# A change to a kernel

A Trainium2 kernel in raw Bass. Each change is traced through the code before it is run; then its result is given, and at the end why.

## The inputs

From the reference program:

~~~python
D_MODEL = 1024
BATCH = 1
SEQ = 128
DEPTH = 1
DEC_BATCH = 1
DEC_SEQ = 512
PAST_LEN = 128
GRID_W = 64
N_DIFF_HEADS = 4
DIFF_HEAD_DIM = 64
ATT_WIDTH = N_DIFF_HEADS * 2 * DIFF_HEAD_DIM
N_FOURIER_GROUPS = 4
FOURIER_GROUP_DIM = 128
FOURIER_WIDTH = N_FOURIER_GROUPS * FOURIER_GROUP_DIM
MIX_WIDTH = ATT_WIDTH + FOURIER_WIDTH
IN_WIDTH = 3 * ATT_WIDTH + FOURIER_WIDTH
ROPE_BASE = 10000.0
Q_BLOCK = 128
N_PEER_HEADS = 8
PEER_KEY_DIM = 256
N_KEYS = 128
N_EXPERTS = N_KEYS * N_KEYS
PEER_TOPK = 16
TOKEN_BLOCK = 128
EPS = 1e-6
kernel_name = "hybrid_diffattn_fnet_peer_dit_step"
_drawn_inputs = setup_inputs
def setup_inputs(seed: int = 0) -> dict:
    key = jax.random.key(seed)
    ks = jax.random.split(key, 24)
    f32 = jnp.float32
    nrm = lambda k, shp, sc: jax.random.normal(k, shp, f32) * sc
    D = D_MODEL
    cshape = (DEC_BATCH, DEPTH, PAST_LEN, N_DIFF_HEADS, 2 * DIFF_HEAD_DIM)
    return {
        "x_prompt": nrm(ks[0], (BATCH, SEQ, D), 1.0),
        "x_sample": nrm(ks[1], (DEC_BATCH, DEC_SEQ, D), 1.0),
        "cache_k": nrm(ks[2], cshape, 1.0),
        "cache_v": nrm(ks[3], cshape, 1.0),
        "c": nrm(ks[4], (DEC_BATCH, D), 1.0),
        "c_ctx": nrm(ks[5], (D,), 1.0),
        "w_mod": nrm(ks[6], (DEPTH, D, 6 * D), D ** -0.5),
        "b_mod": nrm(ks[7], (DEPTH, 6 * D), 0.01),
        "norm1_g": 1.0 + nrm(ks[8], (DEPTH, D), 0.05),
        "w_in": nrm(ks[9], (DEPTH, D, IN_WIDTH), D ** -0.5),
        "lam_q1": nrm(ks[10], (DEPTH, DIFF_HEAD_DIM), 0.1),
        "lam_k1": nrm(ks[11], (DEPTH, DIFF_HEAD_DIM), 0.1),
        "lam_q2": nrm(ks[12], (DEPTH, DIFF_HEAD_DIM), 0.1),
        "lam_k2": nrm(ks[13], (DEPTH, DIFF_HEAD_DIM), 0.1),
        "subln_g": 1.0 + nrm(ks[14], (DEPTH, 2 * DIFF_HEAD_DIM), 0.05),
        "w_fourier": nrm(ks[15], (DEPTH, N_FOURIER_GROUPS, FOURIER_GROUP_DIM, FOURIER_GROUP_DIM), FOURIER_GROUP_DIM ** -0.5),
        "w_out": nrm(ks[16], (DEPTH, MIX_WIDTH, D), MIX_WIDTH ** -0.5),
        "norm2_g": 1.0 + nrm(ks[17], (DEPTH, D), 0.05),
        "w_query": nrm(ks[18], (DEPTH, D, N_PEER_HEADS * PEER_KEY_DIM), D ** -0.5),
        "sub_keys": nrm(ks[19], (DEPTH, N_PEER_HEADS, 2, N_KEYS, PEER_KEY_DIM // 2), (PEER_KEY_DIM // 2) ** -0.5),
        "expert_u": nrm(ks[20], (DEPTH, N_EXPERTS, D), D ** -0.5),
        "expert_v": nrm(ks[21], (DEPTH, N_EXPERTS, D), 0.5),
        "final_g": 1.0 + nrm(ks[22], (D,), 0.05),
    }
def setup_inputs(seed=0):
    import zlib
    import numpy as np
    out = dict(_drawn_inputs(seed))
    spreads = {}
    factors = {'lam_q1': 5.712}
    for name, (base, spread) in spreads.items():
        noise = np.random.default_rng([zlib.crc32(name.encode()), seed]).standard_normal(out[name].shape)
        drawn = base * np.exp(spread * noise) if base else spread * noise
        out[name] = __import__('jax').numpy.asarray(drawn.astype(out[name].dtype))
    for name, factor in factors.items():
        out[name] = (out[name] * factor).astype(out[name].dtype)
    return out
~~~

## The kernel

This version passes the check below. Parts that the changes do not touch are left out, as marked.

~~~python
import math
from contextlib import ExitStack
import numpy as np
import concourse.bass as bass
from concourse import mybir
ds = bass.ds
P = 128
D = 1024
KD = D // P
NBLK = 5
NSMP = 4
H = 4
DH = 64
NC = 512
MOD_CH = 12
IN_CH = 4
OUT_CH = 2
KEYS_S = 640
PH = 8
TOPK = 16
NKEY = 128
SLOTS = PH * TOPK
LAM_INIT = 0.8 - 0.6 * math.exp(-0.3 * 0)
EPS = 1e-6
NEG = -3.0e38
WRING = 3
NB1 = NKEY
GRP = 4
NGRP = NB1 // GRP
TS = NSMP * P
ROWS = 8
RR = 4
ORDER = (1, 2, 3, 4, 0)
QUAD = 4
QUADS = P // QUAD
PARTS = 8
PART = QUADS // PARTS
LR, RR1 = 4, 3
def _phase1_jobs():
    jobs = [(("mod", j), "act") for j in range(MOD_CH)]
    jobs.append((("keyT", "cache"), "act"))
    jobs += [(("hT", b, half), "act") for b in range(NBLK) for half in range(2)]
    for c in ("k", "q"):
        for b in range(NBLK):
# ... lines 45 to 57 left out
def _phase2_jobs():
    jobs = []
    for b in range(NBLK):
        jobs += [(("merge", b, half), "dve") for half in range(2)]
    for b in range(NBLK):
        jobs += [(("h2T", b, half), "act") for half in range(2)]
    def query(b, g):
        return [(("query", b, g), "act"), (("score", b, g), "dve")]
# ... lines 66 to 73 left out
class Banks:
    def __init__(self, jobs, nbanks):
        self.pos = {name: n for n, (name, _) in enumerate(jobs)}
        self.who = [w for _, w in jobs]
        self.nbanks = nbanks
        self.total = len(jobs)
    def emptied(self, n):
        return self.who[n], sum(w == self.who[n] for w in self.who[:n + 1])
    def count(self, who):
        return sum(w == who for w in self.who)
def program(nc, xall, condT, w_mod, b_mod, norm1_g, w_in, lam4, subln_g, w_fourier, w_out, norm2_g,
# ... lines 85 to 87 left out
    ALU, ACT, AX = mybir.AluOpType, mybir.ActivationFunctionType, mybir.AxisListType
    B1, B2 = Banks(_phase1_jobs(), 8), Banks(_phase2_jobs(), 4)
    ctx = ExitStack()
    with ctx:
        def sb(name, shape, dt=f32):
            return ctx.enter_context(nc.sbuf_tensor(name, shape, dt))
        def sem(name):
            return ctx.enter_context(nc.semaphore(name))
# ... lines 96 to 115 left out
        ARENA = 51200
        arena = sb("arena", [P, WO])
        with nc.sbuf_tensor("arena_w", [P, ARENA - WO], f32) as arena_w:
            pass
        def cutout(lo, n, rows=slice(0, P)):
            return arena[rows, lo:lo + n] if lo < WO else arena_w[rows, lo - WO:lo - WO + n]
        X = cutout(XO, 5120).rearrange("p (b d) -> p b d", b=NBLK)
        F = cutout(XO, 2560).rearrange("p (b n) -> p b n", b=NBLK)
# ... lines 124 to 128 left out
        HT = cutout(BO, 5120).rearrange("p (k t) -> p k t", k=KD)
        chunk = cutout(WO, WRING * KD * NC).rearrange("p (r k n) -> p r k n", r=WRING, k=KD)
        H1 = cutout(WO + WRING * KD * NC, 5120).rearrange("p (b d) -> p b d", b=NBLK)
        H2 = [cutout(BO, D)] + [cutout(WO + (MOD_CH + IN_CH) % WRING * KD * NC + b * D, D) for b in range(NSMP)]
        mixT = cutout(WO + WRING * KD * NC, 5120).rearrange("p (k t) -> p k t", k=KD)
        G2 = cutout(G2O, 2048).rearrange("p (c d) -> p c d", c=2)
        M = cutout(MO, 6144).rearrange("p (c w d) -> p c w d", c=2, w=3)
# ... lines 136 to 140 left out
        keys = cutout(BO + 3072, 2048).rearrange("p (g n) -> p g n", g=16)
        gbuf = cutout(WO, NKEY * P).rearrange("p (i t) -> p i t", i=NKEY)
        lhs1 = [cutout(lo + w * 512, 512).rearrange("p (t n) -> p t n", t=QUAD)
                for lo in (WO + 16384, MO + 5120) for w in range(2)]
# ... lines 145 to 157 left out
        posb = cutout(XO + 4992, 128).bitcast(u32).rearrange("p (h j) -> p h j", h=PH)
        acc = cutout(XO, 4096).rearrange("p (b d) -> p b d", b=NSMP)
        acc0 = cutout(XO + 4096, 1024)
        XF = cutout(MO, 5120).rearrange("p (b d) -> p b d", b=NBLK)
# ... lines 162 to 179 left out
        V = creg[:, 5632:8704].rearrange("p (b n) -> p b n", b=6)
        WtT = creg[:, 8704:9984].rearrange("p (r s n) -> p r s n", r=2, s=5)
        ropet = creg[:, 9984:11008].rearrange("p (w n) -> p w n", w=2)
        heads = creg[:, 11008:12032].rearrange("p (r n) -> p r n", r=2)
        ropec = creg[:, 12032:12544].rearrange("p (w b e) -> p w b e", w=2, b=NSMP)
        ktc = creg[:, 13312:13824]
        att = creg[:, 12544:13056]
        squares = creg[:, 9984:10496]
        fold = creg[:, 13824:14848].rearrange("p (m g n) -> p m g n", m=2, g=4)
        wf = creg[:, 14848:15360].rearrange("p (g n) -> p g n", g=4)
        x1_d = nc.dram_tensor("x1_scratch", (NBLK * P, D), f32, kind="Internal").ap()
        gates_d = nc.dram_tensor("gates_scratch", (NB1, P, TS), f32, kind="Internal").ap()
        ps = ctx.enter_context(nc.psum_tensor("ps", [P, 8, NC], f32))
        s_x = sem("s_x"); s_cond = sem("s_cond"); s_const = sem("s_const"); s_bmod = sem("s_bmod")
        s_gbc = sem("s_gbc"); s_kc = sem("s_kc"); s_vc = sem("s_vc"); s_rope = sem("s_rope")
        s_dft = sem("s_dft"); s_wf = sem("s_wf"); s_wq = sem("s_wq"); s_keys = sem("s_keys"); s_fing = sem("s_fing")
        s_chunk = [sem(f"s_chunk{i}") for i in range(WRING)]
        s_chunk_used = sem("s_chunk_used")
        s_xr = [sem(f"s_xr{b}") for b in range(NBLK)]
        s_out = sem("s_out")
        s_set = sem("s_set"); s_exps = sem("s_exps"); s_sil = sem("s_sil")
        s_lamsum = sem("s_lamsum"); s_lamexp = sem("s_lamexp"); s_lam = sem("s_lam")
        s_fill1 = sem("s_fill1"); s_act1 = sem("s_act1"); s_dve1 = sem("s_dve1")
        s_rows = sem("s_rows"); s_bc = sem("s_bc")
        s_sq1 = sem("s_sq1"); s_var1 = sem("s_var1"); s_rstd1 = sem("s_rstd1"); s_h1 = sem("s_h1"); s_mod2 = sem("s_mod2")
        s_head = sem("s_head")
        s_scores = sem("s_scores"); s_amax = sem("s_amax"); s_exp = sem("s_exp"); s_w = sem("s_w")
        s_wT = sem("s_wT"); s_wTc = sem("s_wTc"); s_pv = sem("s_pv"); s_praw = sem("s_praw"); s_asq = sem("s_asq"); s_avar = sem("s_avar")
        s_arstd = sem("s_arstd"); s_att = sem("s_att"); s_attT = sem("s_attT"); s_mix = sem("s_mix")
        s_fill2 = sem("s_fill2"); s_act2 = sem("s_act2"); s_dve2 = sem("s_dve2")
        s_x1 = sem("s_x1"); s_sq2 = sem("s_sq2"); s_var2 = sem("s_var2"); s_rstd2 = sem("s_rstd2"); s_h2 = sem("s_h2")
        s_top = sem("s_top"); s_gexp = sem("s_gexp"); s_idx = sem("s_idx"); s_gate = sem("s_gate")
        s_staged = sem("s_staged"); s_ix = sem("s_ix")
        s_spill = sem("s_spill"); s_xf = sem("s_xf"); s_wq7 = sem("s_wq7")
        s_sel = sem("s_sel"); s_selT = sem("s_selT"); s_diff = sem("s_diff"); s_dsq = sem("s_dsq"); s_lhs1 = sem("s_lhs1"); s_rhs1 = sem("s_rhs1")
        s_gq = sem("s_gq"); s_gev = sem("s_gev"); s_gout = sem("s_gout")
        s_hThi = sem("s_hThi"); s_hTlo = sem("s_hTlo"); s_acc0 = sem("s_acc0")
        s_uin = [sem(f"s_uin{i}") for i in range(2)]
        s_vin = [sem(f"s_vin{i}") for i in range(2)]
        s_gin = [sem(f"s_gin{i}") for i in range(4)]
        s_uhi = sem("s_uhi"); s_ulo = sem("s_ulo"); s_vhi = sem("s_vhi"); s_vlo = sem("s_vlo")
        s_a = sem("s_a"); s_ge = sem("s_ge"); s_c = sem("s_c"); s_chi = sem("s_chi"); s_clo = sem("s_clo")
        s_vb = sem("s_vb"); s_flush = sem("s_flush")
        s_row = [sem(f"s_row{i}") for i in range(RR)]
        s_used = sem("s_used"); s_gelu = sem("s_gelu"); s_coef = sem("s_coef")
        s_x2 = sem("s_x2"); s_sq3 = sem("s_sq3"); s_var3 = sem("s_var3"); s_rstd3 = sem("s_rstd3"); s_y = sem("s_y")
        s_step = sem("s_step"); s_accfree = sem("s_accfree"); s_setp = sem("s_setp")
        DFT_C = MOD_CH + IN_CH
        OUT_C = DFT_C + 1
        CHUNKS = OUT_C + OUT_CH
        IN_ORDER = {"k": 0, "q": 1, "v": 2, "f": 3}
        IN_COL = {"q": 0, "k": 1, "v": 2, "f": 3}
        w_mod_v = w_mod.rearrange("(k p) n -> p k n", p=P)
        w_in_v = w_in.rearrange("(k p) n -> p k n", p=P)
        w_out_v = w_out.rearrange("(k p) n -> p k n", p=P)
        dftS = chunk[:, DFT_C % WRING].rearrange("p (m s) n -> p m s n", m=2)
        w_query_v = w_query.rearrange("(k p) n -> p k n", p=P)
        UNITS = [(b, h) for b in range(NBLK) for h in range(H)]
        def seq(u):
            return 1 if u[0] else 0
        block = ctx.enter_context(nc.Block())
        @block.sync
        def _(sp):
            for i in range(CHUNKS):
                if i == 1:
                    sp.dma_start(X, xall.rearrange("(b p) d -> p b d", p=P)).then_inc(s_x, 16)
                if i >= WRING:
                    sp.wait_ge(s_chunk_used, i - WRING + 1)
                if i < MOD_CH:
                    src = w_mod_v[:, :, i * NC:(i + 1) * NC]
                elif i < DFT_C:
                    c = [IN_COL[x] for x in ("k", "q", "v", "f")][i - MOD_CH]
                    src = w_in_v[:, :, c * NC:(c + 1) * NC]
                elif i == DFT_C:
                    src = dft_seq_d
                else:
                    c = i - OUT_C
                    src = w_out_v[:, :, c * NC:(c + 1) * NC]
                sp.dma_start(chunk[:, i % WRING], src).then_inc(s_chunk[i % WRING], 16)
                if i == DFT_C - 1:
                    sp.wait_ge(s_h1, NBLK)
                    sp.dma_start(dftC, dft_ch_d).then_inc(s_dft, 16)
                    sp.dma_start(wf, w_fourier).then_inc(s_dft, 16)
            sp.wait_ge(s_wT, len(UNITS))
            for b in range(NBLK):
                sp.dma_start(X[:, b], xall[b * P:(b + 1) * P, :]).then_inc(s_xr[b], 16)
            sp.wait_ge(s_mix, NBLK)
            sp.wait_ge(s_out, 32)
            sp.dma_start(wq, w_query_v[:, 0:7, :]).then_inc(s_wq, 16)
            sp.dma_start(wq7, w_query_v[:, 7, :]).then_inc(s_wq7, 16)
            sp.dma_start(keys, keysT).then_inc(s_keys, 16)
            for b in range(NBLK):
                sp.wait_ge(s_x1, 2 * (b + 1))
                sp.dma_start(x1_d[b * P:(b + 1) * P, :], X[:, b]).then_inc(s_spill, 16)
            def load_u(n, r):
                sp.dma_start(U_in[:, r], expert_uT[ds(n, 1)].rearrange("a p k n -> (a p) k n") if not isinstance(n, int)
                             else expert_uT[n]).then_inc(s_uin[r], 16)
            def load_v(n, r):
                sp.dma_start(V_in[:, r], expert_v[ds(n * P, P), :] if not isinstance(n, int)
                             else expert_v[n * P:(n + 1) * P, :]).then_inc(s_vin[r], 16)
            def load_gates(n, j):
                sp.dma_start(gate_in[:, j], gates_d[ds(n, 1)].rearrange("a p t -> (a p) t") if not isinstance(n, int)
                             else gates_d[n]).then_inc(s_gin[j], 16)
            for b in range(1, NBLK):
                if b == NBLK - 1:
                    sp.wait_ge(s_fill2, B2.total)
                    for j in range(2):
                        load_u(j, j)
                sp.wait_ge(s_gev, QUADS * b)
                sp.dma_start(gates_d[:, :, (b - 1) * P:b * P].rearrange("i p t -> p i t"), gbuf).then_inc(s_gout, 16)
            sp.wait_ge(s_gout, 16 * NSMP)
            for j in range(2):
                load_v(j, j)
                load_gates(j, j)
            for j in range(2, GRP):
                sp.wait_ge(s_ulo, j - 1)
                load_u(j, j % 2)
                sp.wait_ge(s_vlo, j - 1)
                load_v(j, j % 2)
                load_gates(j, j)
            with sp.Fori(1, NGRP) as i:
                for j in range(GRP):
                    n = i * GRP + j
                    sp.wait_ge(s_ulo, n - 1)
                    load_u(n, j % 2)
                    sp.wait_ge(s_vlo, n - 1)
                    load_v(n, j % 2)
                    sp.wait_ge(s_c, n - 3)
                    load_gates(n, j)
            sp.dma_start(fing, final_g.unsqueeze(0).broadcast_to([P, D])).then_inc(s_fing, 16)
            sp.wait_ge(s_hTlo, 1)
            sp.dma_start(XF, x1_d.rearrange("(b p) d -> p b d", p=P)).then_inc(s_xf, 16)
            for b in range(NBLK):
                sp.wait_ge(s_y, b + 1)
                sp.dma_start(y[b * P:(b + 1) * P, :], XF[:, b]).then_inc(s_out, 16)
            sp.wait_ge(s_out, 16 * (NBLK + 2))
        @block.gpsimd
        def _(pool):
            pool.iota(iota[:, :], pattern=[[1, NKEY]], base=0, channel_multiplier=0,
                      allow_small_or_imprecise_dtypes=True).then_inc(s_setp, 1)
            pool.memset(powe[:, :], -0.5).then_inc(s_setp, 1)
            pool.wait_ge(s_setp, 2)
            def spread_mod(j):
                pool.wait_ge(s_rows, j + 1)
                part, half = j // 2, j % 2
                cols = slice(half * NC, (half + 1) * NC)
                for c in range(2):
                    if part < 2:
                        dst = M1[:, c, 1 - part, cols]
                    else:
                        dst = G2[:, c, cols] if part == 5 else M[:, c, {2: G1, 3: SH2, 4: SC2}[part], cols]
                    pool.partition_broadcast(dst, rows[32 * c:32 * c + 1, j % 2, :], P).then_inc(s_bc, 1)
            for j in range(4):
# ... lines 333 to 346 left out
            for b in range(1, NBLK):
                pool.wait_ge(s_selT, b)
                for p in range(QUADS):
                    q = (b - 1) * QUADS + p
                    if q >= LR:
                        pool.wait_ge(s_gq, q - LR + 1)
                    pool.tensor_tensor(lhs1[q % LR], iota[:, :].unsqueeze(1).broadcast_to([P, QUAD, NKEY]),
                                       selT[:, b % 2, 1, p * QUAD:(p + 1) * QUAD].unsqueeze(2).broadcast_to([P, QUAD, NKEY]),
# ... lines 355 to 370 left out
            pool.wait_ge(s_idx, 1)
            pool.wait_ge(s_fill2, B2.total)
            for t in range(ROWS // 2):
                fetch(expert_u, 0, t, t < 2, 0)
# ... lines 375 to 384 left out
        def _(act):
# ... lines 386 to 394 left out
            def emptied1():
                return s_act1
# ... lines 397 to 406 left out
            def bank1(*name):
                i = B1.pos[name]
                act.wait_ge(s_fill1, i + 1)
                return ps[:, i % 8, :]
# ... lines 411 to 417 left out
            def heads_out(name, dst):
                act.activation(dst, bank1(*name).rearrange("p (h t) -> p h t", h=H), ACT.Copy,
                               scale=DH ** -0.5 if name[1] == "q" else 1.0).then_inc(s_act1, 1)
# ... lines 421 to 426 left out
            for b in range(NBLK):
                for half in range(2):
                    src = bank1("hT", b, half).rearrange("p (k t) -> p k t", k=4)
                    act.copy(HT[:, 4 * half:4 * half + 4, b * P:(b + 1) * P], src).then_inc(s_act1, 1)
            for ci, c in enumerate(("k", "q")):
                for b in range(NBLK):
# ... lines 433 to 456 left out
            def mix_out(u):
                s, g = u
                src = bank1("fmix", s, g)
                if s == 0:
                    act.copy(mixT[:, 4 + g, 0:P], src[:, 0:P]).then_inc(s_act1, 1)
                else:
                    act.copy(mixT[:, 4 + g, P:NBLK * P], src).then_inc(s_act1, 1)
# ... lines 464 to 470 left out
            def keys_of(b):
                return P if b == 0 else KEYS_S // 2
            def exps(i):
                b, h = UNITS[i]
                for m in range(2):
                    act.wait_ge(s_amax, 2 * i + m + 1)
                    if i >= 2:
                        act.wait_ge(s_w, i - 1)
                    n_ = keys_of(b)
                    z_ = 1 if b == 0 else 2
                    dst = probs[:, i % 2, m, 0:z_ * n_].rearrange("p (z n) -> p z n", n=n_)
                    act.activation(dst, ps[:, 2 * m:2 * m + z_, 0:n_], ACT.Exp, bias=amax[:, i % 2, m:m + 1],
                                   accum_out=asum[:, i % 2, m:m + 1]).then_inc(s_exp, 1)
            def weights_out(i):
                b, h = UNITS[i]
                act.wait_ge(s_wT, i + 1)
                if i >= 2:
                    act.wait_ge(s_pv, i - 1)
                if b == 0:
                    act.copy(WtT[:, i % 2, 0, :], ps[:, 4, 0:P]).then_inc(s_wTc, 1)
                else:
                    act.copy(WtT[:, i % 2, 0:4, :], ps[:, 4, :].rearrange("p (s n) -> p s n", s=4))
                    act.copy(WtT[:, i % 2, 4, :], ps[:, 5, 0:P]).then_inc(s_wTc, 1)
            def att_squares(b):
                act.wait_ge(s_pv, H * (b + 1))
                if b:
                    act.wait_ge(s_attT, b)
                act.copy(att, ps[:, 6, :]).then_inc(s_praw, 1)
                act.wait_ge(s_praw, b + 1)
                for h in range(H):
                    ins = act.activation(squares[:, h * P:(h + 1) * P], att[:, h * P:(h + 1) * P], ACT.Square,
                                         accum_out=ss4[:, 0, h:h + 1])
                ins.then_inc(s_asq, 1)
            def att_out(b):
                act.wait_ge(s_attT, b + 1)
                act.activation(mixT[:, 0:4, b * P:(b + 1) * P], ps[:, 7, :].rearrange("p (h t) -> p h t", h=H),
                               ACT.Copy, scale=lam[:, 7:8]).then_inc(s_mix, 1)
            act.wait_ge(s_lam, 1)
            exps(0)
            for i in range(len(UNITS) + 3):
                if i + 1 < len(UNITS):
                    exps(i + 1)
                if i < len(UNITS):
                    weights_out(i)
                if i % H == 0 and i:
                    att_squares(i // H - 1)
                if i % H == 2 and i > H:
                    att_out(i // H - 1)
            for b in range(NBLK):
                act.wait_ge(s_x1, 2 * (b + 1))
                act.activation(H2[b], X[:, b], ACT.Square, accum_out=ss[:, b:b + 1]).then_inc(s_sq2, 1)
            def bank2(*name):
                i = B2.pos[name]
                act.wait_ge(s_fill2, i + 1)
                return ps[:, i % 4, :]
            act.wait_ge(s_h2, NBLK)
            for b in range(NBLK):
                for half in range(2):
                    src = bank2("h2T", b, half).rearrange("p (k t) -> p k t", k=4)
                    act.copy(h2T[:, 4 * half:4 * half + 4, b * P:(b + 1) * P], src).then_inc(s_act2, 1)
            def one_hot(q):
                act.wait_ge(s_diff, q + 1)
                act.activation(lhs1[q % LR], lhs1[q % LR], ACT.Square).then_inc(s_dsq, 1)
                act.wait_ge(s_dsq, q + 1)
                act.activation(lhs1[q % LR], lhs1[q % LR], ACT.Relu, bias=1.0, scale=-1.0).then_inc(s_lhs1, 1)
            def dense_gates(b, part):
                for p in range(part * PART, (part + 1) * PART):
                    q = (b - 1) * QUADS + p
                    act.wait_ge(s_gq, q + 1)
                    act.copy(gbuf[:, :, p * QUAD:(p + 1) * QUAD],
                             ps[:, 4 + q % 4, :].rearrange("p (t n) -> p n t", t=QUAD)).then_inc(s_gev, 1)
                    if p + LR - 1 < QUADS:
                        one_hot(q + LR - 1)
            def query_out(b, g):
                act.copy(qTq, bank2("query", b, g).rearrange("p (g t) -> p g t", g=4)).then_inc(s_act2, 1)
            def sel_out(b):
                act.copy(selT[:, b % 2], bank2("selT", b)[:, 0:3 * P].rearrange("p (w t) -> p w t", w=3)).then_inc(s_act2, 1)
                act.wait_ge(s_act2, B2.emptied(B2.pos[("selT", b)])[1])
                act.nop().then_inc(s_selT, 1)
                for p in range(LR - 1):
                    one_hot((b - 1) * QUADS + p)
            act.wait_ge(s_spill, 16 * NBLK)
            query_out(ORDER[0], 0)
            query_out(ORDER[0], 1)
            for n, b in enumerate(ORDER):
                if n:
                    sel_out(n)
                if n >= 2:
                    act.wait_ge(s_gout, 16 * (n - 1))
                ahead = [(b, 2), (b, 3)] + ([(ORDER[n + 1], 0), (ORDER[n + 1], 1)] if n + 1 < NBLK else [])
                for part in range(PARTS):
                    if part % 2 and part // 2 < len(ahead):
                        query_out(*ahead[part // 2])
                    if part == PARTS - 3 and n + 1 == NBLK:
                        act.wait_ge(s_fill2, B2.total)
                        act.copy(hT_hi[:, :, :], h2T[:, :, P:]).then_inc(s_hThi, 1)
                    if part == PARTS - 2:
                        act.wait_ge(s_top, n + 1)
                        act.activation(top[:, :, :], top[:, :, :], ACT.Exp).then_inc(s_gexp, 1)
                    if n:
                        dense_gates(n, part)
            def split_u(n, r, k, first):
                act.wait_ge(s_uin[r], k)
                if not first:
                    act.wait_ge(s_a, n - 1)
                act.copy(U_hi[:, r], U_in[:, r]).then_inc(s_uhi, 1)
            def experts(i, first, last):
                for j in range(GRP):
                    n = i * GRP + j
                    if not (last and j == GRP - 1):
                        split_u(n + 1, (j + 1) % 2, 16 * (i * 2 + (j + 1) // 2 + 1), first and j == 0)
                    act.wait_ge(s_vin[j % 2], 16 * (i * 2 + j // 2 + 1))
                    if not first:
                        act.wait_ge(s_vb, 8 * i)
                    act.copy(V_hi[:, j], V_in[:, j % 2]).then_inc(s_vhi, 1)
                    act.wait_ge(s_a, n + 1)
                    if not (first and j < 2):
                        act.wait_ge(s_clo, n - 1)
                    act.activation(act_t[:, j % 2], ps[:, j % 2, :], ACT.Gelu).then_inc(s_ge, 1)
                    act.wait_ge(s_c, n + 1)
                    act.copy(C_hi[:, j], act_t[:, j % 2]).then_inc(s_chi, 1)
            split_u(0, 0, 16, True)
            experts(0, True, False)
            with act.Fori(1, NGRP // 2) as i:
                experts(i, False, False)
            act.wait_ge(s_used, SLOTS)
            act.activation(dots[:, :], dots[:, :], ACT.Gelu).then_inc(s_gelu, 1)
            with act.Fori(NGRP // 2, NGRP - 1) as i:
                experts(i, False, False)
            experts(NGRP - 1, False, True)
            for b in range(NBLK):
                act.wait_ge(s_x2, b + 1)
                act.activation(acc0 if b == 0 else acc[:, b - 1], XF[:, b], ACT.Square, accum_out=ss[:, b:b + 1]).then_inc(s_sq3, 1)
        @block.vector
        def _(dve):
            steps = [0]
            def link(ins):
                steps[0] += 1
                ins.then_inc(s_step, 1)
                dve.wait_ge(s_step, steps[0])
# ... lines 611 to 644 left out
            def bank1(*name):
                i = B1.pos[name]
                dve.wait_ge(s_fill1, i + 1)
                return ps[:, i % 8, :]
            def rope(c, b, count):
# ... lines 650 to 658 left out
                zs = z.rearrange("p (g w e) -> p g w e", g=16, w=2)
                t0 = ropet[:, 0, :].rearrange("p (g e) -> p g e", g=8)
                t1 = ropet[:, 1, :].rearrange("p (g u w e) -> p g u w e", g=8, u=2, w=2)
                zu = z.rearrange("p (g u w e) -> p g u w e", g=8, u=2, w=2)
                cos = ropec[:, 0, b - 1, :].unsqueeze(1).broadcast_to([P, 8, DH])
                sin = ropec[:, 1, b - 1, :].rearrange("p (u w e) -> p u w e", u=2, w=2)
                dve.tensor_tensor(t0, zg, cos, ALU.mult)
                for w in range(2):
                    sw = sin[:, :, w, :].unsqueeze(1).broadcast_to([P, 8, 2, 16])
# ... lines 668 to 674 left out
            for c in ("k", "q"):
                for b in range(1, NBLK):
                    if b == 2 and c == "k":
                        dve.wait_ge(s_out, 16)
                    rope(c, b, count)
# ... lines 680 to 689 left out
            def neg_max(i):
                b, h = UNITS[i]
                z_, n_ = (1, P) if b == 0 else (2, KEYS_S // 2)
                for m in range(2):
                    dve.wait_ge(s_scores, 2 * i + m + 1)
                    if i >= 2:
                        dve.wait_ge(s_exp, 2 * (i - 2) + m + 1)
                    dve.tensor_reduce(amax[:, i % 2, m:m + 1], ps[:, 2 * m:2 * m + z_, 0:n_], AX.XY, ALU.max,
                                      negate=True).then_inc(s_amax, 1)
            def combine(i):
                b, h = UNITS[i]
                n_ = P if b == 0 else KEYS_S
                dve.wait_ge(s_exp, 2 * i + 2)
                link(dve.reciprocal(asum[:, i % 2, :], asum[:, i % 2, :]))
                dve.tensor_tensor(asum[:, i % 2, 1:2], asum[:, i % 2, 1:2], lam[:, 5:6], ALU.mult)
                if i >= 2:
                    dve.wait_ge(s_wT, i - 1)
                link(dve.tensor_scalar(Wt[:, i % 2, 0:n_], probs[:, i % 2, 0, 0:n_], asum[:, i % 2, 0:1], None, ALU.mult))
                dve.scalar_tensor_tensor(out=Wt[:, i % 2, 0:n_], in0=probs[:, i % 2, 1, 0:n_], scalar=asum[:, i % 2, 1:2],
                                         in1=Wt[:, i % 2, 0:n_], op0=ALU.mult, op1=ALU.add).then_inc(s_w, 1)
            def att_var(b):
                dve.wait_ge(s_asq, b + 1)
                dve.tensor_scalar(ss4[:, 0, :], ss4[:, 0, :], 1.0 / P, EPS, ALU.mult, ALU.add).then_inc(s_avar, 1)
            def att_norm(b):
                dve.wait_ge(s_arstd, b + 1)
                a = att.rearrange("p (h e) -> p h e", h=H)
                dve.tensor_tensor(a, a, ss4[:, 1, :].unsqueeze(2).broadcast_to([P, H, P]), ALU.mult).then_inc(s_att, 1)
            neg_max(0)
            for i in range(len(UNITS) + 2):
                if i < len(UNITS):
                    combine(i)
                if i % H == 1 and i > H:
                    att_var(i // H - 1)
                if i + 1 < len(UNITS):
                    neg_max(i + 1)
                if i % H == 1 and i > H:
                    att_norm(i // H - 1)
            def bank2(*name):
                i = B2.pos[name]
                dve.wait_ge(s_fill2, i + 1)
                return ps[:, i % 4, :]
            def make_h2(b):
                c = min(b, 1)
                dve.wait_ge(s_sq2, b + 1)
                dve.tensor_scalar(ss[:, b:b + 1], ss[:, b:b + 1], 1.0 / D, EPS, ALU.mult, ALU.add).then_inc(s_var2, 1)
                dve.wait_ge(s_rstd2, b + 1)
                link(dve.scalar_tensor_tensor(out=H2[b], in0=X[:, b], scalar=rstd[:, b:b + 1],
                                              in1=M[:, c, SC2, :], op0=ALU.mult, op1=ALU.mult))
                dve.tensor_tensor(H2[b], H2[b], M[:, c, SH2, :], ALU.add).then_inc(s_h2, 1)
            for b in range(NBLK):
                c = min(b, 1)
                dve.wait_ge(s_xr[b], 16)
                for half in range(2):
                    cols = slice(half * NC, (half + 1) * NC)
                    src = bank2("merge", b, half)
                    dve.tensor_tensor(H2[b][:, cols], src, M[:, c, G1, cols], ALU.mult).then_inc(s_dve2, 1)
                    dve.wait_ge(s_dve2, B2.emptied(B2.pos[("merge", b, half)])[1])
                    dve.tensor_tensor(X[:, b, cols], X[:, b, cols], H2[b][:, cols], ALU.add).then_inc(s_x1, 1)
                if b:
                    make_h2(b - 1)
            make_h2(NBLK - 1)
            def note(ins):
                steps[0] += 1
                ins.then_inc(s_step, 1)
                return steps[0]
# ... lines 755 to 796 left out
            def select(n):
# ... lines 798 to 805 left out
                if n:
                    dve.wait_ge(s_fill2, B2.pos[("selT", n)] + 1)
                for w, source in ((0, posb), (1, pos)):
                    link(dve.tensor_copy(posf[:, :], source[:, :, :].rearrange("p h j -> p (h j)")))
# ... lines 810 to 817 left out
            def gate_weights(n):
                b = ORDER[n]
                dve.wait_ge(s_gexp, n + 1)
                link(dve.tensor_reduce(gsum[:, 0, :], top[:, :, :], AX.X, ALU.add))
                link(dve.reciprocal(gsum[:, 0, :], gsum[:, 0, :]))
                dve.tensor_tensor(gates[:, min(b, 1), :].rearrange("p (h j) -> p h j", h=PH), top[:, :, :],
                                  gsum[:, 0, :].unsqueeze(2).broadcast_to([P, PH, TOPK]), ALU.mult).then_inc(s_gate, 1)
            def gate_rows(b, part):
                if part == 0:
                    dve.wait_ge(s_selT, b)
                for p in range(part * PART, (part + 1) * PART):
                    q = (b - 1) * QUADS + p
                    if q >= RR1:
                        dve.wait_ge(s_gq, q - RR1 + 1)
                    for t in range(QUAD):
                        at = p * QUAD + t
                        ins = dve.tensor_scalar(rhs1[q % RR1][:, t, :], iota[:, :], selT[:, b % 2, 0, at:at + 1],
                                                selT[:, b % 2, 2, at:at + 1], ALU.is_equal, ALU.mult)
                    ins.then_inc(s_rhs1, 1)
            dve.wait_ge(s_out, 32)
            dve.wait_ge(s_spill, 16 * NBLK)
            for n, b in enumerate(ORDER):
                for g in range(4):
                    key_tops(b, g)
                    if n and g:
                        gate_rows(n, 2 * g - 2)
                    dve.wait_ge(s_step, steps[0])
                    pair_tops(g)
                    if n and g:
                        gate_rows(n, 2 * g - 1)
                dve.wait_ge(s_step, steps[0])
                select(n)
                if n:
                    gate_rows(n, PARTS - 2)
                    gate_rows(n, PARTS - 1)
                if n + 1 == NBLK:
                    dve.wait_ge(s_hThi, 1)
# ... lines 855 to 857 left out
            def split_u(n, r, first):
                dve.wait_ge(s_uhi, n + 1)
                dve.tensor_tensor(U_lo[:, r], U_in[:, r], U_hi[:, r].bitcast(f32), ALU.subtract).then_inc(s_ulo, 1)
            def experts(i, first, last, prompt_row):
                for j in range(GRP):
                    n = i * GRP + j
                    if not (last and j == GRP - 1):
                        split_u(n + 1, (j + 1) % 2, False)
                    dve.wait_ge(s_vhi, n + 1)
# ... lines 867 to 872 left out
                for q in range(8):
                    prompt_row(i, q)
                    dve.wait_ge(s_vb, 8 * i + q + 1)
                    part = acc[:, q // 2, (q % 2) * NC:(q % 2 + 1) * NC]
                    dve.tensor_tensor(part, part, ps[:, 4 + q % 4, :], ALU.add).then_inc(s_flush, 1)
            def dot_row(i, q):
                r = q % RR
                dve.wait_ge(s_row[r], 16 * (2 * i + q // RR + 1))
                at = i * ROWS + q
                dst = dots[:, at:at + 1] if isinstance(at, int) else dots[:, ds(at, 1)]
                dve.scalar_tensor_tensor(out=rowr[:, r, :], in0=rowr[:, r, :], scalar=1.0, in1=H2[0],
                                         op0=ALU.mult, op1=ALU.mult, accum_out=dst).then_inc(s_used, 1)
            def add_row(i, q):
                r = q % RR
                dve.wait_ge(s_row[r], 16 * (2 * i + q // RR + 1))
                dve.wait_ge(s_used, i * ROWS + q)
                at = (i - NGRP // 2) * ROWS + q
                c = coef[:, at:at + 1] if isinstance(at, int) else coef[:, ds(at, 1)]
                dve.scalar_tensor_tensor(out=acc0, in0=rowr[:, r, :], scalar=c, in1=acc0,
                                         op0=ALU.mult, op1=ALU.add).then_inc(s_used, 1)
            split_u(0, 0, True)
            dve.wait_ge(s_gate, NBLK)
            dve.wait_ge(s_gq, QUADS * NSMP)
            dve.memset(cutout(XO, 5120), 0.0).then_inc(s_acc0, 1)
            dve.wait_ge(s_acc0, 1)
# ... lines 898 to 921 left out
        def _(pe):
            def bank1(*name):
                i = B1.pos[name]
                if i >= 8:
                    who, n = B1.emptied(i - 8)
                    pe.wait_ge(s_act1 if who == "act" else s_dve1, n)
                return ps[:, i % 8, :]
            def chunk_ready(i):
                pe.wait_ge(s_chunk[i % WRING], 16 * (i // WRING + 1))
# ... lines 931 to 947 left out
            for b in range(NBLK):
                pe.wait_ge(s_h1, b + 1)
                for half in range(2):
                    out = bank1("hT", b, half)
                    for k in range(4):
                        last = nc.tensor.transpose(out[:, k * P:(k + 1) * P],
                                                   H1[:, b, (4 * half + k) * P:(4 * half + k + 1) * P], ident[:, :])
                    last.then_inc(s_fill1, 1)
            def z(c, b):
# ... lines 957 to 968 left out
            def headT(c, b):
                out = bank1("headT", c, b)
                who, n = B1.emptied(B1.pos[("z", c, b)])
                pe.wait_ge(s_act1 if who == "act" else s_dve1, n)
                for h in range(H):
                    last = nc.tensor.transpose(out[:, h * P:(h + 1) * P], heads[:, b % 2, h * P:(h + 1) * P], ident[:, :])
                last.then_inc(s_fill1, 1)
# ... lines 976 to 989 left out
            def fourier_pos(u):
                s, g = u
                for m, name in enumerate(("fcos", "fsin")):
                    out = bank1(name, s, g)
                    fcols = slice(g * P, (g + 1) * P)
                    if s == 0:
                        last = nc.tensor.matmul(out[:, 0:P], F[:, 0, fcols], dftC[:, m, :], start=True, stop=True)
                    else:
                        for b in range(NSMP):
                            last = nc.tensor.matmul(out, F[:, 1 + b, fcols], dftS[:, m, b, :], start=(b == 0), stop=(b == NSMP - 1))
                    last.then_inc(s_fill1, 1)
            def fourier_ch(u):
                s, g = u
                i = units.index(u)
                w = NC if s else P
                out = bank1("fmix", s, g)
                pe.wait_ge(s_act1, B1.emptied(B1.pos[("fcos", s, g)])[1])
                pe.wait_ge(s_dve1, B1.emptied(B1.pos[("fsin", s, g)])[1])
                nc.tensor.matmul(out[:, 0:w], fold[:, 0, g, :], fstage[:, i % 2, 0, 0:w], start=True, stop=False)
                nc.tensor.matmul(out[:, 0:w], fold[:, 1, g, :], fstage[:, i % 2, 1, 0:w], start=False, stop=True).then_inc(s_fill1, 1)
# ... lines 1010 to 1014 left out
            fourier_ch(units[-1])
            pe.wait_ge(s_fill1, B1.total)
            pe.nop().then_inc(s_chunk_used, 1)
            pe.wait_ge(s_act1, B1.count("act"))
# ... lines 1019 to 1035 left out
            def key_blocks(b):
                return 1 if b == 0 else 5
            def weightsT(i):
                pe.wait_ge(s_w, i + 1)
                if i:
                    pe.wait_ge(s_wTc, i)
                for s in range(key_blocks(UNITS[i][0])):
                    last = nc.tensor.transpose(ps[:, 4 + s // 4, (s % 4) * P:(s % 4) * P + P],
                                               Wt[:, i % 2, s * P:(s + 1) * P], ident[:, :])
                last.then_inc(s_wT, 1)
            def products(i):
                b, h = UNITS[i]
                nk = key_blocks(b)
                pe.wait_ge(s_wTc, i + 1)
                if h == 0 and b:
                    pe.wait_ge(s_praw, b)
                for s in range(nk):
                    vb = 0 if b == 0 else 1 + s
                    last = nc.tensor.matmul(ps[:, 6, h * P:(h + 1) * P], WtT[:, i % 2, s, :], V[:, vb, h * P:(h + 1) * P],
                                            start=(s == 0), stop=(s == nk - 1))
                last.then_inc(s_pv, 1)
            def attT(b):
                pe.wait_ge(s_att, b + 1)
                if b:
                    pe.wait_ge(s_mix, b)
                for h in range(H):
                    last = nc.tensor.transpose(ps[:, 7, h * P:(h + 1) * P], att[:, h * P:(h + 1) * P], ident[:, :])
                last.then_inc(s_attT, 1)
# ... lines 1064 to 1073 left out
            def bank2(*name):
                i = B2.pos[name]
                if i >= 4:
                    who, n = B2.emptied(i - 4)
                    pe.wait_ge(s_act2 if who == "act" else s_dve2, n)
                return ps[:, i % 4, :]
# ... lines 1080 to 1083 left out
            for b in range(NBLK):
                for half in range(2):
                    out = bank2("merge", b, half)
                    for k in range(KD):
                        last = nc.tensor.matmul(out, mixT[:, k, b * P:(b + 1) * P], chunk[:, (OUT_C + half) % WRING, k, :],
                                                start=(k == 0), stop=(k == KD - 1))
                    last.then_inc(s_fill2, 1)
            for b in range(NBLK):
                pe.wait_ge(s_h2, b + 1)
                for half in range(2):
                    out = bank2("h2T", b, half)
                    for k in range(4):
                        last = nc.tensor.transpose(out[:, k * P:(k + 1) * P],
                                                   H2[b][:, (4 * half + k) * P:(4 * half + k + 1) * P], ident[:, :])
                    last.then_inc(s_fill2, 1)
            def query(b, g, half):
                i = B2.pos[("query", b, g)]
                out = bank2("query", b, g) if half == 0 else ps[:, i % 4, :]
# ... lines 1102 to 1107 left out
                if half:
                    last.then_inc(s_fill2, 1)
                    out = bank2("score", b, g)
                    pe.wait_ge(s_act2, B2.emptied(i)[1])
                    for j in range(4):
                        last = nc.tensor.matmul(out[:, j * P:(j + 1) * P], qTq[:, j, :], keys[:, 4 * g + j, :],
                                                start=True, stop=True)
                    last.then_inc(s_fill2, 1)
            def selT_fill(b):
                pe.wait_ge(s_gate, b)
                out = bank2("selT", b)
                for w, src in enumerate((sel[:, 0, :], sel[:, 1, :], gates[:, 1, :])):
                    last = nc.tensor.transpose(out[:, w * P:(w + 1) * P], src, ident[:, :])
                last.then_inc(s_fill2, 1)
            def dense_gates(b, part):
                for p in range(part * PART, (part + 1) * PART):
                    q = (b - 1) * QUADS + p
                    pe.wait_ge(s_lhs1, q + 1)
                    pe.wait_ge(s_rhs1, q + 1)
                    if q >= 4:
                        pe.wait_ge(s_gev, q - 3)
                    for t in range(QUAD):
                        last = nc.tensor.matmul(ps[:, 4 + q % 4, t * P:(t + 1) * P], lhs1[q % LR][:, t, :],
                                                rhs1[q % RR1][:, t, :], start=True, stop=True)
                    last.then_inc(s_gq, 1)
            pe.wait_ge(s_wq, 16)
            pe.wait_ge(s_wq7, 16)
            pe.wait_ge(s_keys, 16)
            pe.wait_ge(s_act2, B2.emptied(B2.pos[("h2T", NBLK - 1, 1)])[1])
            for g in range(2):
                query(ORDER[0], g, 0)
# ... lines 1139 to 1150 left out
            def products3(out, hi, lo, rhi, rlo, start, stop):
                nc.tensor.matmul(out, hi, rhi, start=start, stop=False)
                nc.tensor.matmul(out, hi, rlo, start=False, stop=False)
                return nc.tensor.matmul(out, lo, rhi, start=False, stop=stop)
# ... lines 1155 to 1176 left out
            pe.wait_ge(s_hTlo, 1)
            pe.wait_ge(s_act2, B2.count("act"))
            pe.wait_ge(s_dve2, B2.count("dve"))
            pe.wait_ge(s_gev, QUADS * NSMP)
            experts(0, True)
            with pe.Fori(1, NGRP) as i:
# ... lines 1183 to 1194 left out
    def dft(n):
        a = 2 * np.pi * ((np.arange(n)[:, None] * np.arange(n)[None, :]) % n) / n
        return np.cos(a) / np.sqrt(n), np.sin(a) / np.sqrt(n)
# ... lines 1198 to 1202 left out
def kernel(**inputs):
# ... lines 1204 to 1223 left out
    args = [nc.dram_tensor(f"in_{k}", v.shape, f32, kind="ExternalInput").ap() for k, v in arrays.items()]
    outs = {"y": (NBLK * P, D), "state_k": (P, NC), "state_v": (P, NC)}
    args += [nc.dram_tensor(f"out_{k}", s, f32, kind="ExternalOutput").ap() for k, s in outs.items()]
# ... lines 1227 to 1232 left out
~~~

## The check

Each version is built for the chip and then run in the instruction-level simulator with its race detector on. The run must end, and the outputs must be finite and agree with the reference within bounds. A version can fail by a data race, a semaphore race, a deadlock, NaN or inf, wrong values, a read of memory that it has not written, or a refusal by the build. The simulator fills memory that was never written with NaN and refuses most reads of bytes that still belong to an earlier tile.

## Change 1, to the kernel above

~~~diff
--- before.py
+++ after.py
@@ -212,7 +212,7 @@
         s_staged = sem("s_staged"); s_ix = sem("s_ix")
         s_spill = sem("s_spill"); s_xf = sem("s_xf"); s_wq7 = sem("s_wq7")
         s_sel = sem("s_sel"); s_selT = sem("s_selT"); s_diff = sem("s_diff"); s_dsq = sem("s_dsq"); s_lhs1 = sem("s_lhs1"); s_rhs1 = sem("s_rhs1")
-        s_gq = sem("s_gq"); s_gev = sem("s_gev"); s_gout = sem("s_gout")
+        s_gq = sem("s_gq"); s_gev = sem("s_gev"); s_gout = [sem(f"s_gout{i}") for i in range(2)]
         s_hThi = sem("s_hThi"); s_hTlo = sem("s_hTlo"); s_acc0 = sem("s_acc0")
         s_uin = [sem(f"s_uin{i}") for i in range(2)]
         s_vin = [sem(f"s_vin{i}") for i in range(2)]
@@ -281,13 +281,17 @@
                 sp.dma_start(gate_in[:, j], gates_d[ds(n, 1)].rearrange("a p t -> (a p) t") if not isinstance(n, int)
                              else gates_d[n]).then_inc(s_gin[j], 16)
             for b in range(1, NBLK):
-                if b == NBLK - 1:
-                    sp.wait_ge(s_fill2, B2.total)
-                    for j in range(2):
-                        load_u(j, j)
-                sp.wait_ge(s_gev, QUADS * b)
-                sp.dma_start(gates_d[:, :, (b - 1) * P:b * P].rearrange("i p t -> p i t"), gbuf).then_inc(s_gout, 16)
-            sp.wait_ge(s_gout, 16 * NSMP)
+                for half in range(2):
+                    if b == NBLK - 1 and half:
+                        sp.wait_ge(s_fill2, B2.total)
+                        for j in range(2):
+                            load_u(j, j)
+                    sp.wait_ge(s_gev, QUADS * (b - 1) + QUADS // 2 * (half + 1))
+                    t0 = half * (P // 2)
+                    sp.dma_start(gates_d[:, :, (b - 1) * P + t0:(b - 1) * P + t0 + P // 2].rearrange("i p t -> p i t"),
+                                 gbuf[:, :, t0:t0 + P // 2]).then_inc(s_gout[half], 16)
+            for half in range(2):
+                sp.wait_ge(s_gout[half], 16 * NSMP)
             for j in range(2):
                 load_v(j, j)
                 load_gates(j, j)
@@ -555,8 +559,6 @@
             for n, b in enumerate(ORDER):
                 if n:
                     sel_out(n)
-                if n >= 2:
-                    act.wait_ge(s_gout, 16 * (n - 1))
                 ahead = [(b, 2), (b, 3)] + ([(ORDER[n + 1], 0), (ORDER[n + 1], 1)] if n + 1 < NBLK else [])
                 for part in range(PARTS):
                     if part % 2 and part // 2 < len(ahead):
@@ -567,6 +569,8 @@
                     if part == PARTS - 2:
                         act.wait_ge(s_top, n + 1)
                         act.activation(top[:, :, :], top[:, :, :], ACT.Exp).then_inc(s_gexp, 1)
+                    if n >= 2 and part in (0, PARTS // 2):
+                        act.wait_ge(s_gout[2 * part // PARTS], 16 * (n - 1))
                     if n:
                         dense_gates(n, part)
             def split_u(n, r, k, first):
~~~

### Trace

1. Hunks in order.
 - Semaphore line: `s_gout` changes from one semaphore to a list of two.
 - SP spill loop: each block's copy of `gbuf` to `gates_d` is split into two column halves, with `s_gev` thresholds in steps of 16. `load_u(0,0)` and `load_u(1,1)` move from before the last block's copy to between its halves. The final wait covers both list members.
 - ACT, before the parts loop: the wait `s_gout >= 16*(n-1)` goes.
 - ACT, in the parts loop: for n >= 2, at part 0 and part 4, a wait on one member.

2. Semaphore supply and naming. Counting the printed `sem(...)` allocations gives about 117 before and 118 after, and the Trainium skill's overview gives 256 per NeuronCore. The printed uses of `s_gout` are the SP increment, the SP final wait and the ACT wait, and all three now index the list. Left-out lines of the Pool, PE and DVE bodies cannot be checked for another use; nothing printed shows one.

3. Do the thresholds match the columns? `QUADS = 32`, `PARTS = 8`, `PART = 4`. ACT writes `gbuf[:, :, p*QUAD:(p+1)*QUAD]` and increments `s_gev` once per p.
 - b=1, half 0: the wait is 32*0+16*1 = 16. Quads p=0..15 are done, which is columns 0..63. The DMA reads `gbuf[:, :, 0:64]`.
 - b=1, half 1: the wait is 32, columns 64..127.
 - b=2: 48 and 64. b=4: 112 and 128.
 Each increment sits on the copy itself, and ACT is strict FIFO, so the 16th increment means the 16 copies have completed. Every byte read is written first.

4. Destination slices. For b=1 they are 0:64 and 64:128; for b=3, 256:320 and 320:384; for b=4, 384:448 and 448:512, which is TS = 512. The eight slices are disjoint and cover all of `gates_d` on its last axis. Source and destination shapes are both [128, 128, 64].

5. Is the new DMA pattern legal? On the SBUF side, dim 0 is the partition, then i with step 128 elements and count 128, then t with step 1 and count 64. No later dim steps partitions. On the DRAM side p steps 512, i steps 65536, t steps 1. The last dim is contiguous, 256 bytes per run. Runs: 128*128 = 16384, over 16 engines 1024 each, plus the completion one, far under the 65,535 per engine in the Trainium skill's DMA page. Below 512 bytes that page describes slower read-modify-write as a line-rate matter. Could neighbouring 256-byte runs from halves 0 and 1 disturb each other? The page states lost updates for accumulating DMAs beside other accesses; these are plain copies to disjoint bytes, so no such rule applies.

6. Can ACT overwrite columns that a copy still reads? The index `2*part // PARTS` parses as (2*part)//8: part 0 gives 0, part 4 gives 1.
 - n=2, part 0: waits `s_gout[0] >= 16`, met by b=1 half 0. Parts 0..3 write columns 0..63 only, p = 0..15.
 - n=2, part 4: waits `s_gout[1] >= 16`, met by b=1 half 1, then parts 4..7 write columns 64..127.
 - n=3: 32 and 32. n=4: 48 and 48, that is b=1..3.
 During parts 0..3 of n=2 the half 1 copy of b=1 may still read columns 64..127, which those parts do not write. While a half 0 copy runs, ACT goes on to parts 4..7 of the same block, again other bytes. The write-after-read is closed in both halves.

7. Could one member's count be met by mixed increments? Two DMAs in flight on one semaphore would make an intermediate threshold unsafe. For `s_gout[0]`, b=2 half 0 is issued after `s_gev >= 48`; ACT reaches increment 33 only after its own wait `s_gout[0] >= 16`. So b=1 half 0 is complete before b=2 half 0 starts. For `s_gout[1]`, b=2 half 1 needs `s_gev >= 64`, and increments 49..64 come after the part 4 wait on `s_gout[1] >= 16`. The middle trip b=3 and the last b=4 follow the same chain at 32 and 48. A single `s_gout` would have had both halves in flight at once; the two members avoid that.

8. Is there a cycle? At n=4 ACT needs b=3 half 0, issued after gev 80, and b=3 half 1, issued after gev 96. Both stand in SP's order ahead of the `s_fill2` wait, which now comes after b=4 half 0. ACT finishes n=3 with gev 96, so both are issued unconditionally. Then b=4 half 0 waits for 112, reached at the end of part 3, whose own waits are `s_gout[0] >= 48`, `s_gq`, the bank fills, and `s_diff` and `s_dsq` in `one_hot`. Next SP waits `s_fill2 >= B2.total`: PE supplies it, helped by ACT's `query_out` at parts 1 and 3 and by DVE. None of these wait for b=4's copies or for `s_uin`. Part 5 of ACT waits for the same total without SP. Then SP waits for 128. No loop closes.

9. Does the later `load_u` starve or race anything? Its printed consumer, ACT `split_u(0, 0, 16, True)`, comes after the whole ORDER loop, and DVE's `split_u` waits `s_uhi`. SP reaches the loads without either. The guard `s_fill2 >= B2.total` still stands directly before them, so the bytes under `U_in` are freed no earlier than before. The load can be later only.

10. What went with the removed early wait? Between its old place and part 0's `dense_gates` there is no `query_out` (part 0 is even). Now `query_out` at parts 1 and 3 may run while the second half of the former block is being read. It writes `qTq`. Does `qTq` lie in `gbuf`? It is written by ACT while the current block's `gbuf` is partly filled, at parts 1, 3, 5 and 7, and that content must survive until the copy, so an overlap would spoil the gates already. `hT_hi` at part 5 comes after both waits, as does the DVE part that waits `s_hThi`. `top` Exp at part 6 likewise.

11. `one_hot(q + LR - 1)` runs ahead of the waits and touches `lhs1` at WO+16384 or MO+5120. `gbuf` spans WO to WO+16384 (128*128), so the ring begins exactly at its end, with no shared byte. In `sel_out` the first three one-hots precede the waits on the same ground.

12. Reuse after the last block. `load_v` and `load_gates` follow waits of 64 on each member, all eight copies. `gates_d` is therefore fully written before the first `gates_d[0]` read, and any overlay of `V_in` or `gate_in` on `gbuf` is after its readers. SP's later `load_u`, `load_v` and `load_gates` calls are behind the same waits. ACT's `V_hi` copies wait `s_vin`, behind the same point.

13. PSUM banks: PE still waits `s_gev >= q-3` before refilling bank 4+q%4, while ACT merely pauses at part 4. A pause there holds PE at three quads ahead, with SP independent of PE at that moment. No bank pair gains overlap.

14. Weighing: nothing found survives. The riskiest new access is the write of columns 0..63 for block n while the second half of the former block is still being read; it is closed by `act.wait_ge(s_gout[2 * part // PARTS], 16 * (n - 1))` at parts 0 and 4 with the disjoint slices. The remaining doubt is an unseen use of `s_gout`. The forecast is a pass.

Verdict before the run: it passes the check (chance of passing: 91 in 100).

### Result

The version passed the check.

## Why change 1 passed

A near version failed with a semaphore race:

~~~text
SemaphoreRace: Activation (I-1532) waits for semaphore $179 s_gout >= 16, which can be met by SP (I-113) (incremented it to 16) and also by SP (I-115) (incremented it to 32): on hardware the wait may pass after either.
~~~

From that version to this one:

~~~diff
--- before.py
+++ after.py
@@ -213,5 +213,5 @@
         s_spill = sem("s_spill"); s_xf = sem("s_xf"); s_wq7 = sem("s_wq7")
         s_sel = sem("s_sel"); s_selT = sem("s_selT"); s_diff = sem("s_diff"); s_dsq = sem("s_dsq"); s_lhs1 = sem("s_lhs1"); s_rhs1 = sem("s_rhs1")
-        s_gq = sem("s_gq"); s_gev = sem("s_gev"); s_gout = sem("s_gout")
+        s_gq = sem("s_gq"); s_gev = sem("s_gev"); s_gout = [sem(f"s_gout{i}") for i in range(2)]
         s_hThi = sem("s_hThi"); s_hTlo = sem("s_hTlo"); s_acc0 = sem("s_acc0")
         s_uin = [sem(f"s_uin{i}") for i in range(2)]
@@ -290,6 +290,7 @@
                     t0 = half * (P // 2)
                     sp.dma_start(gates_d[:, :, (b - 1) * P + t0:(b - 1) * P + t0 + P // 2].rearrange("i p t -> p i t"),
-                                 gbuf[:, :, t0:t0 + P // 2]).then_inc(s_gout, 16)
-            sp.wait_ge(s_gout, 32 * NSMP)
+                                 gbuf[:, :, t0:t0 + P // 2]).then_inc(s_gout[half], 16)
+            for half in range(2):
+                sp.wait_ge(s_gout[half], 16 * NSMP)
             for j in range(2):
                 load_v(j, j)
@@ -570,5 +571,5 @@
                         act.activation(top[:, :, :], top[:, :, :], ACT.Exp).then_inc(s_gexp, 1)
                     if n >= 2 and part in (0, PARTS // 2):
-                        act.wait_ge(s_gout, 16 * (2 * (n - 2) + (1 if part == 0 else 2)))
+                        act.wait_ge(s_gout[2 * part // PARTS], 16 * (n - 1))
                     if n:
                         dense_gates(n, part)
~~~

The easiest break is ACT refilling `gbuf` while SP's copies still read it. At n=2 parts 0 to 3 it overwrites columns 0..63, and before part 0 it must know that block 1's first half copy has ended. SP issues the second half copy after `s_gev` reaches 32 and waits for no completion of the first, so both can be in flight. The near version had both increment one `s_gout`. Its message says that ACT's `s_gout >= 16` can be met by I-113 or by I-115. These raise the count to 16 and to 32, so they are the first two copies, block 1's half 0 and half 1.

Here `.then_inc(s_gout[half], 16)` and `act.wait_ge(s_gout[2 * part // PARTS], 16 * (n - 1))` give each column half its own count: part 0 reads member 0, part 4 reads member 1. Within one member the copies are serial. Block 2's half 0 needs `s_gev >= 48`, and increments 33..48 come after ACT's wait for 16 on member 0. Half 1 needs 64, whose increments 49..64 follow the wait on member 1.

The deciding rule comes from the message and from the Trainium skill's DMA page: copies in flight on one semaphore can fill each other's count. The columns written between the two waits are 0..63, which the half 1 copy does not read.

On a chip. No chip run of this version is shown, and a pass in the simulator leaves that open.

The trace in hindsight. The forecast was right. Step 7 decided it: it showed that each member has one copy in flight and that a single `s_gout` would have had two; step 6 tied each wait to its columns. Step 13's conclusion holds: the copy that ACT waits for at n=4 part 4, block 3's half 1, is issued before `sp.wait_ge(s_fill2, B2.total)`. Recounted: 117 semaphores become 118; the thresholds are 16, 32, 48, 64, 80, 96, 112, 128; each copy has 16384 runs, 1024 per engine.

Step 10 on `qTq` and step 9 on `U_in` argue without the printed addresses, and step 2 could not see every body. The pass settles, for the simulator, the doubt about an unseen use of `s_gout` and those overlays.

To carry over. When one DMA is split into pieces that can be in flight together, check that a wait for the first piece counts only that piece, and that each later copy on the same semaphore is ordered after that wait, as here, or after the increments that the wait counts. Then match each wait to the exact slice overwritten after it.
